# A change to a kernel

A Trainium2 kernel in raw Bass. Each change is traced through the code before it is run; then its result is given, and at the end why.

## The inputs

From the reference program:

~~~python
D_MODEL = 1024
BATCH = 1
SEQ = 256
DEPTH = 2
N_META = 16
BLK = 128
PAD = BLK - N_META
ROPE_THETA = 10000.0
EPS = 1e-6
NEG = -1e30
FOX_HEADS = 8
FOX_DH = 64
MLA_HEADS = 8
MLA_NOPE = 64
MLA_ROPE = 32
MLA_V = 64
MLA_QLORA = 384
MLA_KVLORA = 256
SWA_HEADS = 8
SWA_KV_HEADS = 2
SWA_DH = 64
WINDOW = 128
BRANCH_W = 512
N_BRANCH = 3
SPLIT_SIZES = (
    FOX_HEADS * FOX_DH, FOX_HEADS * FOX_DH, FOX_HEADS * FOX_DH, FOX_HEADS, BRANCH_W,
    MLA_QLORA, MLA_KVLORA, MLA_ROPE, BRANCH_W,
    SWA_HEADS * SWA_DH, SWA_KV_HEADS * SWA_DH, SWA_KV_HEADS * SWA_DH, BRANCH_W,
    N_BRANCH * D_MODEL,
)
N_IN = sum(SPLIT_SIZES)
MIX_W = D_MODEL // 4
N_BRANCH_2 = 4
CHUNK = 64
ROPE_BASE = 10000.0
CONV_K = 4
RET_HEADS = 4
RET_DK = MIX_W // RET_HEADS
RET_DV = MIX_W // RET_HEADS
SSD_HEADS = 4
SSD_P = MIX_W // SSD_HEADS
SSD_N = 128
SSD_GROUPS = 2
SSD_CONV_CH = MIX_W + 2 * SSD_GROUPS * SSD_N
GLA_HEADS = 4
GLA_DK = MIX_W // (2 * GLA_HEADS)
GLA_DV = MIX_W // GLA_HEADS
def setup_inputs(seed=0):
    out = dict(first_inputs(seed))
    for name, value in second_inputs(seed + 1).items():
        if name != "x":
            out[name + "_2"] = value
    return out
def setup_inputs(seed=0):
    import zlib
    import numpy as np
    out = dict(_drawn_inputs(seed))
    spreads = {}
    factors = {'norm_g': 3.106,
     'g_cq': 8.0,
     'g_ckv': 6.299,
     'sinks': 5.607,
     'ret_norm_g_2': 20.437,
     'ssd_conv_b_2': 3.099,
     'ssd_norm_g_2': 11.948,
     'gla_b_alpha_2': 3.5,
     'gla_norm_g_2': 21.0,
     'ml_conv_b_2': 7.532,
     'ml_b_i_2': 64.0,
     'ml_norm_g_2': 22.315,
     'final_norm_g_2': 7.742,
     'ffn_norm_g_2': 6.651}
    for name, (base, spread) in spreads.items():
        noise = np.random.default_rng([zlib.crc32(name.encode()), seed]).standard_normal(out[name].shape)
        drawn = base * np.exp(spread * noise) if base else spread * noise
        out[name] = jnp.asarray(drawn.astype(out[name].dtype))
    for name, factor in factors.items():
        out[name] = (out[name] * factor).astype(out[name].dtype)
    return out
~~~

## The kernel

This version passes the check below. Parts that the changes do not touch are left out, as marked.

~~~python
from contextlib import ExitStack
import numpy as np
import concourse.bass as bass
from concourse import mybir
F32 = mybir.dt.float32
F32R = mybir.dt.float32r
U32 = mybir.dt.uint32
ALU = mybir.AluOpType
ACT = mybir.ActivationFunctionType
AX = mybir.AxisListType
P = 128
D = 1024
KT = D // P
DEPTH = 2
META = 16
# ... lines 16 to 27 left out
LV = [64, 32, 16, 8, 4, 2, 1]
FF = 2816
EXPERTS = 8
NF = FF // P
CAP = 104
# ... lines 33 to 38 stand in the diff
TILES = 3 * UPS
def constants():
    f = np.float32
    cols, parts = {}, []
    def put(name, a):
        full = np.zeros((P, a.shape[1]), f)
        full[:a.shape[0]] = a
        at = sum(x.shape[1] for x in parts)
# ... lines 47 to 76 left out
    first = sum(x.shape[1] for x in parts)
# ... lines 78 to 84 left out
    put("iota", np.tile(np.arange(1, CAP + 1, dtype=f), (P, 1)))
    put("first", np.tile(np.arange(8, 0, -1, dtype=f), (P, 1)))
# ... lines 87 to 92 left out
def build(nc, a, consts, out, events):
    ccols, _, c_shared, c_first = constants()
    with ExitStack() as ctx:
# ... lines 96 to 120 left out
        def carve(*shape):
            n = int(np.prod(shape))
            top[0] += n
            first = top[0] - n
# ... lines 125 to 150 left out
        sq = carve(KT, TA)
        rstd = carve(2, TA)
        eps = carve(4)
# ... lines 154 to 157 left out
        stat = carve(2, 16)
        mark = top[0] = -(-top[0] // 8) * 8
        def const(name, parts=P):
            at, n = ccols[name]
            if at < c_shared:
                return cs[0:parts, at:at + n]
            if at < c_first:
                return cs1[0:parts, at - c_shared:at - c_shared + n]
            return cs2[0:parts, at - c_first:at - c_first + n]
# ... lines 167 to 186 left out
        T = SEQ
# ... lines 188 to 197 left out
        par2 = carve(620)
# ... lines 199 to 217 left out
        for place in (at_xbc, upper):
# ... lines 219 to 226 left out
        ytok = sq.rearrange("p a b -> p (a b)")[:, 0:2 * D].rearrange("p (t d) -> p t d", t=2)
        x2, h2 = x[:, :, META:TA], h[:, :, 0:T]
# ... lines 229 to 246 left out
        raw, raw_r = map(list, zip(*[carve_both(2048) for _ in range(6)]))
        top[0] = mark
        hi_f, hi_r = zip(*[high_places(2048) for _ in range(HI)])
# ... lines 250 to 262 left out
        act_f, act_h = high_places(2, 2 * CAP)
        act_l = high_places(2, 2 * CAP)[1]
        act_e = carve(2, 2 * P)
        gt_r = high_places(T)[1]
        pall_f, pall_r = zip(*[high_places(2, CAP) for _ in range(2)])
        htok_f, htok_h = high_places(2, D)
        htok_l = high_places(2, D)[1]
        route = carve(18, 16)
# ... lines 271 to 277 left out
        passes = route[:, 17, 0:1].bitcast(mybir.dt.int32)
        banks = [ctx.enter_context(nc.psum_tensor(f"bank{i}", [P, 512], F32)) for i in range(8)]
        ACC = banks[0:2]
        SB = banks[2:4]
        TB = banks[4:6]
        XB = banks[6]
        OB = banks[7]
        sems, counts = {}, {}
        value_of = [None]
        def family(name):
            if name not in sems:
                sems[name] = ctx.enter_context(nc.semaphore(name))
                counts[name] = 0
            return sems[name]
        def sig(name, *key, by=1):
            s = family(name)
            counts[name] += by
            new[(name, *key)] = counts[name]
            value_of[0] = s, counts[name]
            return s, by
        def at(name, *key):
            return family(name), events.get((name, *key), 1)
        w_loaded = [family(f"w_loaded{i}") for i in range(NSLOT)]
        block = ctx.enter_context(nc.Block())
        unit = {}
# ... lines 303 to 313 left out
        def full(eng, *name):
            n = unit[name]
            eng.wait_ge(*at(f"acc_full{n % 2}", *name))
            return ACC[n % 2]
        def free(*name):
            n = unit[name]
            s = family(f"acc_free{n % 2}")
            value_of[0] = s, n // 2 + 1
            return s, 1
        def evacuated(*name):
            n = unit[name]
            return family(f"acc_free{n % 2}"), n // 2 + 1
# ... lines 326 to 332 left out
            def settle(self):
                if self.last:
                    self.eng.wait_ge(*self.last)
        pcol, pcol2, param_dmas = {}, {}, []
# ... lines 337 to 339 left out
        def pc(name, i=0, parts=P, at_=0):
            c, par_ = (pcol1[name][0] + i, par1) if name in pcol1 else (pcol2[name][0] + i, par2)
            return par_[at_:at_ + parts, c:c + 1]
# ... lines 343 to 402 left out
        R = [r for l in range(DEPTH) for r in ropes(l)] + [r for l in range(DEPTH) for r in ropes2(l)]
# ... lines 404 to 407 left out
        NORM_SETS = (range(0, 3), range(3, 7))
# ... lines 409 to 465 left out
        YB = [*SB, *TB]
# ... lines 467 to 478 left out
        def mlp(pe, l, total):
            def down(c):
                f0, nf = STEPS[c]
                for F in range(f0, f0 + nf):
# ... lines 483 to 486 left out
                    for j in range(KT):
                        for i, (w_, a_) in enumerate(((high, a_h), (low, a_h), (high, a_l))):
                            ins = pe.matmul(YB[j // 2][:, (j % 2) * T:(j % 2 + 1) * T], w_[:, j * P:(j + 1) * P], a_,
                                            start=(F == 0 and j % 2 == 0 and i == 0), stop=(F == NF - 1 and i == 2),
                                            skip_group_check=True)
                    ins.then_inc(*sig("down_done", F))
            for c, (f0, nf) in enumerate(STEPS):
                for f in range(nf):
# ... lines 495 to 506 left out
                    order = [(m, k, i) for m in range(2) for k in range(KT) for i in range(3)]
                    if F == 0:
                        order = [(m, k, i) for m in range(2) for k in range(KT) for i in (0, 2)] + \
                            [(m, k, 1) for m in range(2) for k in range(KT)]
                    for m, k, i in order:
# ... lines 512 to 514 left out
                        w_, h_, event = ((high, src[0], "h_high"), (high, src[1], "h_ready"), (low, src[0], None))[i]
# ... lines 516 to 526 left out
        def transposes(pe, g):
# ... lines 528 to 532 left out
            p, bank, side = sm[g % 2], TB[g % 2], XB[0:META, 2 * P * (g % 2):2 * P * (g % 2 + 1)]
# ... lines 534 to 569 left out
        def up_tile(g, half):
            return 2 * g + half if g < 2 else 4 + 3 * (g - 2) + half
        def down_tile(d):
            return 3 * d + 6 if d < UPS - 2 else TILES - UPS + d
        def turns(eng, body):
            eng.wait_ge(*at("passes_known"))
            n = eng.value_load(passes[0:1, :], min_val=1, max_val=PASSES)
            with eng.Fori(0, n) as p:
                body(p)
            return n
        def tile_done(p, n):
# ... lines 581 to 617 stand in the diff
                                            start=(t == 0 and part is htok_h), stop=(t == 1 and part is htok_l))
# ... lines 619 to 624 stand in the diff
                                           picked[0:CAP, (4 * j + k) * P:(4 * j + k + 1) * P], const("ident", CAP)[:, 0:CAP])
                    if j:
                        for t in range(2):
                            ins = pe.matmul(OB[0:CAP, 4 * CAP:4 * CAP + 1], pall_f[e % 2][:, t, :],
                                            route[:, 5, 8 * t + e:8 * t + e + 1], start=(t == 0), stop=(t == 1))
                    ins.then_inc(family("m_gathered"), 1)
            def slot_turn(p, e):
                pe.wait_ge(family("m_he"), p * 2 * EXPERTS + min(2 * e + 4, 2 * EXPERTS))
                for t in range(2):
                    ins = pe.transpose(XB[0:CAP, t * P:(t + 1) * P], pall_f[e % 2][:, t, :], const("ident"))
                ins.then_inc(family("m_gt_full"), 1)
            def up(p, g):
# ... lines 637 to 641 left out
                for half in range(2):
# ... lines 643 to 649 left out
                    ins.then_inc(family("m_done"), 1)
            def turn(p, g):
                pe.wait_ge(family("m_hidden"), p * UPS + g + 1)
# ... lines 653 to 656 left out
            def down(p, d):
                e, c = divmod(d, HALF)
                n = down_tile(d)
                pe.wait_ge(family("m_split"), p * TILES + n + 1)
# ... lines 661 to 678 stand in the diff
                    for part in (ye_h, ye_l):
# ... lines 680 to 685 stand in the diff
                for g in range(UPS + 2):
                    e, c = divmod(g, HALF)
                    if g < UPS:
                        up(p, g)
# ... lines 690 to 695 left out
                    if c == 8 and e + 1 < EXPERTS:
                        if e:
                            pe.wait_ge(family("m_added"), p * 4 * EXPERTS + 4 * e)
                        gather(p, e + 1)
                    if c == 9 and e + 1 < EXPERTS:
# ... lines 701 to 726 stand in the diff
            act.wait_ge(*at("top_diff"))
            A(route[:, 7, 0:2], route[:, 6, 0:2], ACT.Exp).then_inc(*sig("top_exp"))
            def high(p, n):
                act.wait_ge(family(f"m_raw{n % RAW}"), p * (16 * TILES // RAW) + 16 * (n // RAW + 1))
                act.wait_ge(*tile_done(p, n - HI))
                cp(hi_r[n % HI], raw[n % RAW]).then_inc(family("m_high"), 1)
            def he_high(p, e, j):
                act.wait_ge(family("m_gathered"), p * 2 * EXPERTS + 2 * e + j + 1)
                cp(he_h[e % 2][:, 4 * j:4 * j + 4, :], (XB, OB)[j][:, 0:4 * CAP].rearrange("p (k c) -> p k c", k=4))\
                    .then_inc(family("m_he_high"), 1)
            def picked_out(p, e):
                for j in range(2):
                    act.wait_ge(family("m_picked"), p * 2 * EXPERTS + 2 * e + j + 1)
                    cp(picked[0:CAP, 512 * j:512 * j + 512], (XB, OB)[j][0:CAP, :]).then_inc(family("m_picked_out"), 1)
            def expert_in(p, e):
                he_high(p, e, 0)
                he_high(p, e, 1)
# ... lines 744 to 751 stand in the diff
                    e, c = divmod(s, HALF)
                    if c == 3 and e:
                        y_high(p, e - 1)
                    if s < UPS:
# ... lines 756 to 760 left out
                    if s == UPS:
                        high(p, down_tile(UPS - 2))
                        high(p, down_tile(UPS - 1))
                    if 1 <= s <= UPS:
# ... lines 765 to 773 stand in the diff
                        expert_in(p, e + 1)
# ... lines 775 to 783 stand in the diff
            S3, TS, TTn = V.scalar_tensor_tensor, V.tensor_scalar, V.tensor_tensor
            def both(i):
                return route[:, i, :].rearrange("p (t e) -> p t e", t=2)
            lt, eq, oh1, oh2, sel, gate, pos = both(0), both(1), both(2), both(3), both(4), both(5), both(8)
# ... lines 788 to 824 stand in the diff
            st(V.reciprocal(route[:, 13, 0:2], route[:, 12, 0:2]))
            st.settle()
            st(TTn(route[:, 14, 0:2], route[:, 13, 0:2], route[:, 7, 0:2], ALU.mult))
            st.settle()
# ... lines 829 to 845 stand in the diff
                TTn(raw_r[n % RAW], raw[n % RAW], hi_f[n % HI], ALU.subtract).then_inc(family("m_split"), 1)
            def he_low(p, e, j):
                dve.wait_ge(family("m_he_high"), p * 2 * EXPERTS + 2 * e + j + 1)
                if j:
# ... lines 850 to 861 stand in the diff
                    dve.wait_ge(family("m_y_high"), p * 2 * EXPERTS + 2 * e + j + 1)
                    TTn(ye_l[0:CAP, part], SB[j][0:CAP, :], ye_f[0:CAP, part], ALU.subtract).then_inc(family("m_y_low"), 1)
            def add(p, e, r):
# ... lines 865 to 872 stand in the diff
                        y_low(p, e - 1)
                    if s < UPS:
                        low(p, up_tile(s, 0))
                        if s == 0:
# ... lines 877 to 882 left out
                    if 1 <= s <= UPS:
                        g = s - 1
                        dve.wait_ge(family("m_tanh"), p * UPS + g + 1)
                        S3(out=hid[2 + g % 2][0:CAP, 0:T], in0=hid[g % 2][0:CAP, 0:T], scalar=1.0,
                           in1=ACC[g % 2][0:CAP, 0:T], op0=ALU.add, op1=ALU.mult).then_inc(family("m_silu"), 1)
                        dve.wait_ge(family("m_silu"), p * UPS + g + 1)
                        S3(out=act_e[0:CAP, g % 2, :], in0=hid[2 + g % 2][0:CAP, 0:T],
                           scalar=slot_gate[0:CAP, g // HALF % 2:g // HALF % 2 + 1], in1=ACC[g % 2][0:CAP, T:2 * T], op0=ALU.mult, op1=ALU.mult).then_inc(family("m_hidden"), 1)
                    if s >= 2:
                        dve.wait_ge(family("m_act_high"), p * UPS + s - 1)
# ... lines 893 to 896 left out
                    if 4 <= c < 8 and e:
                        add(p, e - 1, c - 4)
                    if c == 4 and e + 1 < EXPERTS:
                        place(p, e + 1)
# ... lines 901 to 915 stand in the diff
                n = unit[name] = len(unit)
                if n >= 2:
# ... lines 918 to 923 stand in the diff
                    ins = pe.matmul(out(bank), lhsT, rhs, start=(i == 0), stop=(i == len(mms) - 1))
                ins.then_inc(*sig(f"acc_full{unit[name] % 2}", *name))
                if chunk is not None:
                    last_use[chunk] = (f"acc_full{unit[name] % 2}", *name)
# ... lines 928 to 935 left out
            def split_pieces(src, kt, c, cuts):
                n, first = len(chunks), len(tiles)
# ... lines 938 to 943 left out
            def gemm3(name, ch, c0, m, operands, out, slots=tuple(range(KT)), key=None, src=(hh, hl), half=None):
                n, first, high, low = ch
# ... lines 946 to 949 left out
                bank = ACC[unit[name] % 2] if half else open_group(name)
                kinds = ((high, src[0], "h_high"), (high, src[1], "h_ready"), (low, src[0], None))
                kt = range(len(slots))
                order = [(k, i) for k in kt for i in range(3)]
                if key is not None:
                    order = [(k, i) for k in kt for i in (0, 2)] + [(k, 1) for k in kt]
                for k, i in order:
                    w_, h_, event = kinds[i]
# ... lines 958 to 970 left out
            def gemm3_two(names, ch, cols, m, lo, n, key, src=(hh, hl), between=None):
                first, high, low = ch[1:]
                tile = max(i for i in range(first, len(tiles)) if tiles[i][1] < cols[1] + m)
                two = [open_group(name) for name in names]
                kinds = ((high, src[0], "h_high"), (low, src[0], None), (high, src[1], "h_ready"))
                for part in ((0, 1), (2,)):
                    if part == (2,) and between:
                        between()
                    for name, bank, c0 in zip(names, two, cols):
# ... lines 980 to 983 left out
                        for k in range(KT):
                            for i in part:
                                w_, h_, event = kinds[i]
# ... lines 987 to 999 left out
            def total(bank, key, acc, n):
# ... lines 1001 to 1010 left out
            for j in range(KT):
                bank = open_group(("xt", j))
# ... lines 1013 to 1147 left out
            for l in range(DEPTH):
# ... lines 1149 to 1208 left out
                bank = open_group(("rt", l))
# ... lines 1210 to 1213 left out
                for t in range(2):
                    bank = open_group(("sxt", l, t))
# ... lines 1216 to 1240 left out
                for n in range(4):
                    for j in range(KT):
# ... lines 1243 to 1246 left out
                        gemm3(("br2", l, n, j // 2), ch, j % 4 * P, P, lambda w_, h_: (w_, h_[:, 0:T]),
                              lambda b: b[:, j % 2 * T:(j % 2 + 1) * T], slots=(0, 1), src=y2_places[n][1:],
                              key=None if j else ("branch2", l, n), half=j % 2)
                        if n < 2 and j % 4 in GATED:
                            gate_units(1)
                for j in range(KT):
# ... lines 1253 to 1282 stand in the diff
                if n >= NSLOT:
                    sp.wait_ge(*at(*last_use[n - NSLOT]))
                for o, k, c, src in chunks[n]:
                    sp.dma_start(wring[n % NSLOT][:, o:o + k * c].rearrange("p (k c) -> p k c", k=k), src)\
                        .then_inc(*sig(f"w_loaded{n % NSLOT}", n, by=16))
            def mlp_step(c):
                f0, nf = STEPS[c]
                if c >= 3:
                    sp.wait_ge(*at("down_done", sum(STEPS[c - 3]) - 1))
                lo, hi = f0 * P, (f0 + nf) * P
                for m, w in enumerate((a["ffn_w1_2"], a["ffn_w3_2"])):
                    sp.dma_start(mring[c % 3][:, 2048 * m:2048 * m + KT * nf * P].rearrange("p (k c) -> p k c", k=KT),
                                 w[0][:, lo:hi].rearrange("(k p) c -> p k c", p=P)).then_inc(*sig(f"mlp_w13_{c % 3}", c, by=16))
# ... lines 1296 to 1306 left out
            for n in range(mid):
# ... lines 1308 to 1313 left out
                if n >= params2_from[0]:
                    for dst, src in later[:6]:
                        sp.dma_start(dst, src, allow_slow_non_contiguous=True)\
                            .then_inc(*sig("mix_gains" if len(later) == len(param_dmas) - n1 else "params2", by=16))
                        later = later[1:]
            assert not later
            sp.wait_ge(*at("mix_done", 0))
            for c in range(12):
                if c == 2:
                    sp.wait_ge(*at("up1", 1))
                    for i in range(2):
                        sp.wait_ge(*at("raw_moved", i))
                mlp_step(c)
            for n in range(mid, len(chunks)):
# ... lines 1328 to 1339 stand in the diff
            pl = Steps(pool, "pool_own")
            pl(pool.memset(eps[:, 0:1], EPS))
            pl.settle()
            pl(pool.memset(eps[:, 1:2], EPS * EPS))
# ... lines 1344 to 1374 left out
        def _(act):
            A, cp = nc.scalar.activation, nc.scalar.copy
# ... lines 1377 to 1381 left out
            def freed_by(i):
                s_, _, _ = tiles[i]
# ... lines 1384 to 1387 left out
            def high_parts(until, done=None):
                while high_no[0] < until and (done is None or freed_by(high_no[0]) <= done):
                    i = high_no[0]
                    high_no[0] += 1
                    s_, c0, c1 = tiles[i]
                    n, kt, c, first = splits[s_]
# ... lines 1394 to 1438 left out
                        raw_tile(("raw", l), raw1, "norm_g0", x, k, TA)
# ... lines 1440 to 1606 left out
            for l in range(DEPTH):
# ... lines 1608 to 1768 left out
                if l == 0:
# ... lines 1770 to 1777 left out
                    for F in range(NF):
# ... lines 1779 to 1783 left out
                        act_high(F)
                        if F + 1 < NF:
                            down_high(F + 1)
                        if F >= NF - 2:
# ... lines 1788 to 1805 stand in the diff
            st = Steps(dve, "dve_own")
            for b in TB:
                st(V.memset(b[0:P, 0:META], 0.0))
            dve.wait_ge(*at("memory_set"))
# ... lines 1810 to 1854 left out
            def low_until(until):
                while low_no[0] < until:
                    i = low_no[0]
                    low_no[0] += 1
                    s_, c0, c1 = tiles[i]
# ... lines 1860 to 1934 left out
                st(V.tensor_tensor_scan(tsc[0:8, 2, :], const("ones", 8)[:, 0:1].broadcast_to((8, TA)),
                                        tsc[0:8, 3, :], 0.0, ALU.mult, ALU.add))
# ... lines 1937 to 2133 left out
                st(V.tensor_tensor_scan(dst, const("ones")[n0:n1_, 0:1].broadcast_to((n1_ - n0, T)), src, 0.0,
                                        ALU.mult, op))
# ... lines 2136 to 2158 left out
            for l in range(DEPTH):
# ... lines 2160 to 2376 left out
                for n in range(4):
                    for j in range(KT // 2):
# ... lines 2379 to 2382 left out
                        two = slice(2 * j, 2 * j + 2)
# ... lines 2384 to 2419 left out
                if l == 0:
# ... lines 2421 to 2447 left out
                    dve.wait_ge(*at("down_done", NF - 1))
                    st(V.tensor_copy(stat[0:1, 0, 14:15], stat[0:1, 0, 13:14]), sig("ffn_done"))
                    for j in range(KT):
                        st(TTn(x2[:, j, :], YB[j // 2][:, (j % 2) * T:(j % 2 + 1) * T], x2[:, j, :], ALU.add),
# ... lines 2452 to 2469 stand in the diff
    from concourse.bass_utils import run_bass_kernel_spmd
    arrays = {name: np.ascontiguousarray(v) for name, v in inputs.items()}
    arrays["consts"] = constants()[1]
    w1, w3, w2 = (arrays.pop(f"moe_w{i}_2")[0] for i in (1, 3, 2))
    moe = np.empty((EXPERTS, HALF, 3, P, 2048), np.float32)
# ... lines 2475 to 2491 left out
~~~

## The check

Each version is built for the chip and then run in the instruction-level simulator with its race detector on. The run must end, and the outputs must be finite and agree with the reference within bounds. A version can fail by a data race, a semaphore race, a deadlock, NaN or inf, wrong values, a read of memory that it has not written, or a refusal by the build. The simulator fills memory that was never written with NaN and refuses most reads of bytes that still belong to an earlier tile.

## Change 1, to the kernel above

~~~diff
--- before.py
+++ after.py
@@ -33,6 +33,7 @@
 PASSES = -(-SEQ // CAP)
 W2B = 384
 RAW = 8
+AHEAD_MOE = 6
 HI = 4
 HALF = NF // 2
 UPS = EXPERTS * HALF
@@ -581,37 +582,39 @@
             return family("m_done"), p * TILES + n + 1 + RAW
         def gained(k):
             return (asc, tsc)[k // 4][:, k % 4, 0:T]
-        token_root, token_scale = route[:, 17, 8:10], route[:, 17, 10:12]
-        def moe_pe(pe, gemm, open_group):
-            two = [open_group(("logit", t)) for t in range(2)]
-            for k in range(KT):
-                pe.wait_ge(*at("gained", k))
-                c = pcol2["router"][0] + 8 * k
+        token_root, token_scale, token_sum = route[:, 17, 8:10], route[:, 17, 10:12], route[:, 17, 12:14]
+        flat_h = h.rearrange("p a b -> p (a b)")
+        gain_row, square_out = flat_h[:, 0:D], [flat_h[:, D + i * T:D + (i + 1) * T] for i in range(4)]
+        def by_bank(v):
+            return v.rearrange("p (a q c) -> p q a c", a=2, q=2)
+        def moe_pe(pe, logit, open_group):
+            def tokens(c):
                 for t in range(2):
-                    ins = pe.matmul(two[t][:, 0:8], gained(k)[:, t * P:(t + 1) * P], par2[:, c:c + 8],
-                                    start=(k == 0), stop=(k == KT - 1))
-                    if k == KT - 1:
-                        ins.then_inc(*sig(f"acc_full{unit['logit', t] % 2}", "logit", t))
+                    for k in range(4):
+                        ins = pe.transpose(YB[2 * t + c][:, k * P:(k + 1) * P], gained(4 * c + k)[:, t * P:(t + 1) * P],
+                                           const("ident"))
+                    ins.then_inc(*sig("htok_full", t, c))
+            tokens(0)
+            logit(KT - 1)
             pe.sem_inc(family("m_done"), 1)
             pe.wait_ge(*at("squares_added", ("ffn", 1), False))
             for t in range(2):
                 ins = pe.matmul(XB[:, t:t + 1], sq[:, 0, t * P:(t + 1) * P], const("ones")[:, 0:1], start=True, stop=True)
             ins.then_inc(*sig("token_sums", 0))
-            for t in range(2):
-                for c in range(2):
-                    for k in range(4):
-                        ins = pe.transpose(YB[2 * t + c][:, k * P:(k + 1) * P], gained(4 * c + k)[:, t * P:(t + 1) * P],
-                                           const("ident"))
-                    ins.then_inc(*sig("htok_full", t, c))
+            tokens(1)
             pe.wait_ge(*at("chosen"))
             sel0, sel1, tri = route[:, 4, 0:8], route[:, 4, 8:16], act_e[:, 0, 0:P]
-            gemm(("place", 0), [(tri, sel0)], lambda b: b[:, 0:8])
-            gemm(("place", 1), [(const("ones"), sel0), (tri, sel1)], lambda b: b[:, 0:8])
-            gemm(("total",), [(const("ones"), sel0), (const("ones"), sel1)], lambda b: b[:, 0:8])
-            pe.wait_ge(*evacuated("total"))
+            bank = open_group(("place",))
+            for i, (c, lhsT, rhs, last) in enumerate(((0, tri, sel0, True), (8, const("ones"), sel0, False), (8, tri, sel1, True),
+                                                      (16, const("ones"), sel0, False), (16, const("ones"), sel1, True))):
+                ins = pe.matmul(bank[:, c:c + 8], lhsT, rhs, start=(i == 0), stop=last, skip_group_check=True)
+            ins.then_inc(*sig(f"acc_full{unit['place',] % 2}", "place"))
+            pe.wait_ge(*evacuated("place"))
             def gather(p, e):
                 pe.wait_ge(family("m_pall"), p * EXPERTS + e + 1)
                 for j in range(2):
+                    if e == 0:
+                        pe.wait_ge(*at("htok_low", 1, j))
                     for t in range(2):
                         for part in (htok_h, htok_l):
                             ins = pe.matmul((XB, OB)[j][0:CAP, :], pall_r[e % 2][:, t, :], part[:, t, 512 * j:512 * j + 512],
@@ -619,6 +622,8 @@
                     ins.then_inc(family("m_picked"), 1)
             def spread(p, e):
                 pe.wait_ge(family("m_picked_out"), p * 2 * EXPERTS + 2 * e + 2)
+                if e == 0:
+                    pe.wait_ge(*at("gates_known"))
                 for j in range(2):
                     for k in range(4):
                         ins = pe.transpose((XB, OB)[j][:, k * CAP:(k + 1) * CAP],
@@ -661,18 +666,23 @@
                 pe.wait_ge(family("m_act"), p * UPS + d + 1)
                 if c == 0 and e:
                     pe.wait_ge(family("m_y_low"), p * 2 * EXPERTS + 2 * e)
-                for f in range(2):
-                    for half in range(2):
-                        at_ = f * D + 512 * half
-                        for i, (a_, w_) in enumerate(((act_h, hi_r[n % HI]), (act_h, raw_r[n % RAW]), (act_l, hi_r[n % HI]))):
-                            ins = pe.matmul(SB[half][0:CAP, :], a_[:, d % 2, f * CAP:(f + 1) * CAP], w_[:, at_:at_ + 512],
-                                            start=(c == 0 and f == 0 and i == 0),
-                                            stop=(c == HALF - 1 and f == 1 and i == 2))
+                halves = [(f, half) for f in range(2) for half in range(2)]
+                if c == HALF - 1:
+                    halves.sort(key=lambda v: v[1])
+                for f, half in halves:
+                    at_ = f * D + 512 * half
+                    for i, (a_, w_) in enumerate(((act_h, hi_r[n % HI]), (act_h, raw_r[n % RAW]), (act_l, hi_r[n % HI]))):
+                        ins = pe.matmul(SB[half][0:CAP, :], a_[:, d % 2, f * CAP:(f + 1) * CAP], w_[:, at_:at_ + 512],
+                                        start=(c == 0 and f == 0 and i == 0),
+                                        stop=(c == HALF - 1 and f == 1 and i == 2))
+                    if c == HALF - 1 and (f, half) == (1, 0):
+                        ins.then_inc(family("m_half"), 1)
                 ins.then_inc(family("m_done"), 1)
             def scatter(p, e, r):
                 if r == 0:
                     pe.wait_ge(family("m_gt"), p * EXPERTS + e + 1)
-                    pe.wait_ge(family("m_y_low"), p * 2 * EXPERTS + 2 * e + 2)
+                if r % 2 == 0:
+                    pe.wait_ge(family("m_y_low"), p * 2 * EXPERTS + 2 * e + r // 2 + 1)
                 if r >= 2:
                     pe.wait_ge(family("m_added"), p * 4 * EXPERTS + 4 * e + r - 1)
                 for j in range(2):
@@ -680,6 +690,13 @@
                         ins = pe.matmul((XB, OB)[r % 2][:, j * T:(j + 1) * T], part[0:CAP, (2 * r + j) * P:(2 * r + j + 1) * P],
                                         gt_r[0:CAP, :], start=(part is ye_h), stop=(part is ye_l))
                 ins.then_inc(family("m_scattered"), 1)
+            def turn_out(p, r):
+                pe.wait_ge(family("m_added"), p * 4 * EXPERTS + 4 * (EXPERTS - 1) + r + 1)
+                for t in range(2):
+                    for j in range(2):
+                        c = r // 2 * T + j * P
+                        ins = pe.transpose(YB[2 * t + r % 2][:, c:c + P], x2[:, 2 * r + j, t * P:(t + 1) * P], const("ident"))
+                    ins.then_inc(family("m_out_full"), 1)
             def body(p):
                 gather(p, 0)
                 spread(p, 0)
@@ -701,26 +718,40 @@
                         spread(p, e + 1)
                     if c == 10:
                         slot_turn(p, e)
-                for r in range(4):
+                for r in range(3):
                     scatter(p, EXPERTS - 1, r)
-                pe.wait_ge(family("m_added"), p * 4 * EXPERTS + 4 * EXPERTS)
+                turn_out(p, 0)
+                scatter(p, EXPERTS - 1, 3)
+                for r in range(1, 4):
+                    turn_out(p, r)
+                pe.wait_ge(family("m_out_sums"), p + 1)
+                pe.wait_ge(family("m_out_gained"), p * 4 + 4)
             turns(pe, body)
         def moe_sync(sp):
+            order = {}
+            for g in range(UPS):
+                order.update({up_tile(g, half): (g, half) for half in range(2)})
+                order[down_tile(g)] = g, 2
+            def load(p, n):
+                s_, j = order[n % TILES]
+                sp.wait_ge(family("m_done"), p * TILES + n + 1)
+                sp.dma_start(raw[n % RAW], a["moe"][s_ // HALF, s_ % HALF, j]).then_inc(family(f"m_raw{n % RAW}"), 16)
             def body(p):
-                for g in range(UPS + 2):
-                    parts = [(g, half) for half in range(2)] if g < UPS else []
-                    for s_, j in parts + ([(g - 2, 2)] if g >= 2 else []):
-                        n = up_tile(s_, j) if j < 2 else down_tile(s_)
-                        sp.wait_ge(family("m_done"), p * TILES + n + 1)
-                        sp.dma_start(raw[n % RAW], a["moe"][s_ // HALF, s_ % HALF, j]).then_inc(family(f"m_raw{n % RAW}"), 16)
-            turns(sp, body)
+                for n in range(AHEAD_MOE, TILES + AHEAD_MOE):
+                    load(p, n)
+            for n in range(AHEAD_MOE):
+                load(0, n)
+            sp.wait_ge(*at("logits"))
+            sp.dma_start(gain_row, a["final_norm_g_2"].rearrange("(r d) -> r d", r=1).broadcast_to((P, D)))\
+                .then_inc(*sig("gain_row", by=16))
+            return turns(sp, body)
         def moe_act(act):
             A, cp = nc.scalar.activation, nc.scalar.copy
             act.wait_ge(*at("token_sums", 0))
             A(token_root, XB[:, 0:2], ACT.Sqrt, bias=eps[:, 0:1], scale=1.0 / D).then_inc(*sig("token_root", 0))
             act.wait_ge(*at("token_scale", 0))
-            for t in range(2):
-                for c in range(2):
+            for c in range(2):
+                for t in range(2):
                     act.wait_ge(*at("htok_full", t, c))
                     A(htok_h[:, t, 512 * c:512 * c + 512], YB[2 * t + c][:, :], ACT.Identity, scale=token_scale[:, t:t + 1])\
                         .then_inc(*sig("htok_high", t, c))
@@ -744,8 +775,11 @@
                 A(slot_gate[0:CAP, e % 2:e % 2 + 1], OB[0:CAP, 4 * CAP:4 * CAP + 1], ACT.Copy, scale=0.5)\
                     .then_inc(family("m_slot_gate"), 1)
             def y_high(p, e):
-                act.wait_ge(*tile_done(p, down_tile(HALF * e + HALF - 1)))
                 for j in range(2):
+                    if j:
+                        act.wait_ge(*tile_done(p, down_tile(HALF * e + HALF - 1)))
+                    else:
+                        act.wait_ge(family("m_half"), p * EXPERTS + e + 1)
                     cp(ye_h[0:CAP, 512 * j:512 * j + 512], SB[j][0:CAP, :]).then_inc(family("m_y_high"), 1)
             def body(p):
                 for s in range(UPS + 2):
@@ -765,9 +799,6 @@
                         act.wait_ge(*tile_done(p, up_tile(s - 1, 1)))
                         A(hid[(s - 1) % 2][0:CAP, 0:T], ACC[(s - 1) % 2][0:CAP, 0:T], ACT.Tanh, scale=0.5)\
                             .then_inc(family("m_tanh"), 1)
-                    if c == 0 and e:
-                        act.wait_ge(family("m_gt_full"), p * EXPERTS + e)
-                        cp(gt_r[0:CAP, :], XB[0:CAP, 0:T]).then_inc(family("m_gt"), 1)
                     if c == 9 and e + 1 < EXPERTS:
                         picked_out(p, e + 1)
                     if c == 10 and e + 1 < EXPERTS:
@@ -775,9 +806,20 @@
                     if s >= 2:
                         act.wait_ge(family("m_turned"), p * UPS + s - 1)
                         cp(act_h[:, s % 2, :], TB[s % 2][:, 0:2 * CAP]).then_inc(family("m_act_high"), 1)
+                        if c == 0 and e:
+                            act.wait_ge(family("m_gt_full"), p * EXPERTS + e)
+                            cp(gt_r[0:CAP, :], XB[0:CAP, 0:T]).then_inc(family("m_gt"), 1)
                         if s < UPS:
                             high(p, down_tile(s - 2))
                 y_high(p, EXPERTS - 1)
+                for r in range(4):
+                    for t in range(2):
+                        if r >= 2:
+                            act.wait_ge(family("m_out_squares"), p * 8 + 2 * r + t - 3)
+                        act.wait_ge(family("m_out_full"), p * 8 + 2 * r + t + 1)
+                        A(square_out[2 * (r % 2) + t], YB[2 * t + r % 2][:, r // 2 * T:r // 2 * T + T], ACT.Square,
+                          accum_out=route[:, 16, 4 * t + r:4 * t + r + 1]).then_inc(family("m_out_squares"), 1)
+                act.wait_ge(family("m_out_sums"), p + 1)
             turns(act, body)
         def moe_dve(dve, st):
             V = nc.vector
@@ -788,37 +830,55 @@
             m1, m2, dd, fm = route[:, 9, 0:2], route[:, 10, 0:2], route[:, 6, 0:2], route[:, 11, 0:2]
             def wide(v):
                 return v.unsqueeze(2).broadcast_to((P, 2, 8))
+            dve.wait_ge(*at("logits"))
+            st.settle()
+            st(V.tensor_copy(lt, OB[:, 0:16].rearrange("p (t e) -> p t e", t=2)))
+            def first_max(best, onehot):
+                st.settle()
+                st(V.tensor_reduce(best, lt, AX.X, ALU.max))
+                st.settle()
+                st(TTn(eq, lt, wide(best), ALU.is_equal))
+                st.settle()
+                for t in range(2):
+                    st(TTn(eq[:, t, :], eq[:, t, :], const("first"), ALU.mult))
+                st.settle()
+                st(V.tensor_reduce(fm, eq, AX.X, ALU.max))
+                st.settle()
+                st(TTn(onehot, eq, wide(fm), ALU.is_equal))
+                st.settle()
+            first_max(m1, oh1)
+            st(TS(act_e[:, 0, 0:P], const("segmask")[:, 0:P], 0.0, None, ALU.is_equal))
             dve.wait_ge(*at("token_root", 0))
             st(V.reciprocal(token_scale, token_root), sig("token_scale", 0))
-            st.settle()
-            for t in range(2):
-                b = full(dve, "logit", t)
-                st(TS(lt[:, t, :], b[:, 0:8], token_scale[:, t:t + 1], None, ALU.mult), free("logit", t))
-            def first_max(best, onehot):
-                st.settle()
-                st(V.tensor_reduce(best, lt, AX.X, ALU.max))
-                st.settle()
-                st(TTn(eq, lt, wide(best), ALU.is_equal))
-                st.settle()
-                for t in range(2):
-                    st(TTn(eq[:, t, :], eq[:, t, :], const("first"), ALU.mult))
-                st.settle()
-                st(V.tensor_reduce(fm, eq, AX.X, ALU.max))
-                st.settle()
-                st(TTn(onehot, eq, wide(fm), ALU.is_equal))
-                st.settle()
-            first_max(m1, oh1)
             st(S3(out=lt, in0=oh1, scalar=NEG, in1=lt, op0=ALU.mult, op1=ALU.add))
             first_max(m2, oh2)
-            st(TTn(dd, m2, m1, ALU.subtract), sig("top_diff"))
-            st(TS(act_e[:, 0, 0:P], const("segmask")[:, 0:P], 0.0, None, ALU.is_equal))
             st(TTn(sel, oh1, oh2, ALU.add), sig("chosen"))
-            for t in range(2):
-                for c in range(2):
+            st(TTn(dd, m2, m1, ALU.subtract))
+            st.settle()
+            st(TTn(dd, dd, token_scale, ALU.mult), sig("top_diff"))
+            def tokens_low(c):
+                for t in range(2):
                     part = slice(512 * c, 512 * c + 512)
                     dve.wait_ge(*at("htok_high", t, c))
                     st(S3(out=htok_l[:, t, part], in0=YB[2 * t + c][:, :], scalar=token_scale[:, t:t + 1],
-                          in1=htok_f[:, t, part], op0=ALU.mult, op1=ALU.subtract))
+                          in1=htok_f[:, t, part], op0=ALU.mult, op1=ALU.subtract), sig("htok_low", t, c))
+            def place(p, e):
+                if e >= 2:
+                    dve.wait_ge(family("m_gt_full"), p * EXPERTS + e - 1)
+                for t in range(2):
+                    ins = TS(pall_r[e % 2][:, t, :], const("iota"), pos[:, t, e:e + 1], None, ALU.is_equal)
+                ins.then_inc(family("m_pall"), 1)
+            tokens_low(0)
+            b = full(dve, "place")
+            st(V.tensor_reduce(route[:, 15, 0:1], b[:, 16:24], AX.X, ALU.max))
+            st(TTn(pos, sel, b[:, 0:16].rearrange("p (t e) -> p t e", t=2), ALU.mult), free("place"))
+            st.settle()
+            st(TS(route[:, 15, 1:2], route[:, 15, 0:1], CAP + 0.5, 1.0, ALU.is_gt, ALU.add))
+            st(TS(route[:, 15, 2:3], route[:, 15, 0:1], 2 * CAP + 0.5, None, ALU.is_gt))
+            st.settle()
+            st(TTn(passes, route[:, 15, 1:2], route[:, 15, 2:3], ALU.add), sig("passes_known"))
+            place(0, 0)
+            tokens_low(1)
             dve.wait_ge(*at("top_exp"))
             st(TS(route[:, 12, 0:2], route[:, 7, 0:2], 1.0, None, ALU.add))
             st.settle()
@@ -829,17 +889,8 @@
             st(TTn(gate, oh1, wide(route[:, 13, 0:2]), ALU.mult))
             st(TTn(eq, oh2, wide(route[:, 14, 0:2]), ALU.mult))
             st.settle()
-            st(TTn(gate, gate, eq, ALU.add))
-            for t in range(2):
-                b = full(dve, "place", t)
-                st(TTn(pos[:, t, :], sel[:, t, :], b[:, 0:8], ALU.mult), free("place", t))
-            b = full(dve, "total")
-            st(V.tensor_reduce(route[:, 15, 0:1], b[:, 0:8], AX.X, ALU.max), free("total"))
-            st.settle()
-            st(TS(route[:, 15, 1:2], route[:, 15, 0:1], CAP + 0.5, 1.0, ALU.is_gt, ALU.add))
-            st(TS(route[:, 15, 2:3], route[:, 15, 0:1], 2 * CAP + 0.5, None, ALU.is_gt))
-            st.settle()
-            st(TTn(passes, route[:, 15, 1:2], route[:, 15, 2:3], ALU.add), sig("passes_known"))
+            st(TTn(gate, gate, eq, ALU.add), sig("gates_known"))
+            dve.wait_ge(*at("gain_row"))
             assert PASSES == 3
             def low(p, n):
                 dve.wait_ge(family("m_high"), p * TILES + n + 1)
@@ -850,12 +901,6 @@
                     dve.wait_ge(family("m_slot_gate"), p * EXPERTS + e + 1)
                 TTn(he_l[e % 2][:, 4 * j:4 * j + 4, :], (XB, OB)[j][:, 0:4 * CAP].rearrange("p (k c) -> p k c", k=4),
                     he_f[e % 2][:, 4 * j:4 * j + 4, :], ALU.subtract).then_inc(family("m_he"), 1)
-            def place(p, e):
-                if e >= 2:
-                    dve.wait_ge(family("m_gt_full"), p * EXPERTS + e - 1)
-                for t in range(2):
-                    ins = TS(pall_r[e % 2][:, t, :], const("iota"), pos[:, t, e:e + 1], None, ALU.is_equal)
-                ins.then_inc(family("m_pall"), 1)
             def y_low(p, e):
                 for j in range(2):
                     part = slice(512 * j, 512 * j + 512)
@@ -865,8 +910,11 @@
                 dve.wait_ge(family("m_scattered"), p * 4 * EXPERTS + 4 * e + r + 1)
                 v = x2[:, 2 * r:2 * r + 2, :]
                 TTn(v, (XB, OB)[r % 2][:, :].rearrange("p (j c) -> p j c", j=2), v, ALU.add).then_inc(family("m_added"), 1)
+            def out_gained(p, r):
+                dve.wait_ge(family("m_out_squares"), p * 8 + 2 * r + 1)
+                TTn(ytok[:, 0, r * T:(r + 1) * T], YB[r % 2][:, r // 2 * T:r // 2 * T + T], gain_row[:, r * T:(r + 1) * T],
+                    ALU.mult).then_inc(family("m_out_gained"), 1)
             def body(p):
-                place(p, 0)
                 for s in range(UPS + 2):
                     e, c = divmod(s, HALF)
                     if c == 3 and e:
@@ -901,15 +949,20 @@
                     if c == 10 and e + 1 < EXPERTS:
                         he_low(p, e + 1, 0)
                         he_low(p, e + 1, 1)
-                y_low(p, EXPERTS - 1)
-                for r in range(4):
-                    add(p, EXPERTS - 1, r)
                 dve.wait_ge(family("m_gt_full"), p * EXPERTS + EXPERTS)
                 TS(pos, pos, -float(CAP), None, ALU.add).then_inc(family("m_moved"), 1)
                 dve.wait_ge(family("m_moved"), p + 1)
-            n = turns(dve, body)
-            dve.wait_ge(family("m_added"), n * (EXPERTS * 4))
-            V.memset(route[:, 16, 1:2], 0.0).then_inc(*sig("moe_added"))
+                place(p + 1, 0)
+                y_low(p, EXPERTS - 1)
+                add(p, EXPERTS - 1, 0)
+                for r in range(1, 4):
+                    add(p, EXPERTS - 1, r)
+                    out_gained(p, r - 1)
+                out_gained(p, 3)
+                dve.wait_ge(family("m_out_squares"), p * 8 + 8)
+                V.tensor_reduce(token_sum, route[:, 16, 0:8].rearrange("p (t r) -> p t r", t=2), AX.X, ALU.add)\
+                    .then_inc(family("m_out_sums"), 1)
+            turns(dve, body)
         @block.tensor
         def _(pe):
             def open_group(name):
@@ -918,6 +971,14 @@
                     old = next(k for k, v in unit.items() if v == n - 2)
                     pe.wait_ge(*evacuated(*old))
                 return ACC[n % 2]
+            def logit(k):
+                pe.wait_ge(*at("gained", k))
+                c = pcol2["router"][0] + 8 * k
+                for t in range(2):
+                    ins = pe.matmul(OB[:, 8 * t:8 * t + 8], gained(k)[:, t * P:(t + 1) * P], par2[:, c:c + 8],
+                                    start=(k == 0 and t == 0), stop=(k == KT - 1), skip_group_check=True)
+                if k == KT - 1:
+                    ins.then_inc(*sig("logits"))
             def gemm(name, mms, out, chunk=None):
                 bank = open_group(name)
                 for i, (lhsT, rhs) in enumerate(mms):
@@ -1253,30 +1314,19 @@
                     if j % 2 == 0:
                         ch = split_chunk(a["w_out_2"], l, j * P, (j + 2) * P)
                     feat3(("wo2", l, j), ch, j % 2 * P, P, T, key=None if j else ("merged2", l))
+                    if l and not j:
+                        pe.sem_inc(family("m_done"), AHEAD_MOE)
+                    if l and j:
+                        logit(j - 1)
                 phase_end.append(len(tiles))
                 if l:
-                    pe.sem_inc(family("m_done"), RAW - 1)
+                    pe.sem_inc(family("m_done"), RAW - 1 - AHEAD_MOE)
                 if l == 0:
                     chunks_before_ffn[0] = len(chunks)
                     splits_before_ffn[0] = len(splits)
                     mlp(pe, l, total)
                 else:
-                    moe_pe(pe, gemm, open_group)
-            for k in range(KT):
-                if k % 4 == 0:
-                    pe.wait_ge(*at(("act_squares", "dve_squares")[k // 4]))
-            for t in range(2):
-                for k in range(KT):
-                    ins = pe.matmul(XB[:, t:t + 1], sq[:, k, t * P:(t + 1) * P], const("ones")[:, 0:1],
-                                    start=(k == 0), stop=(k == KT - 1))
-            ins.then_inc(*sig("token_sums", 1))
-            for c in range(2):
-                pe.wait_ge(*at(("act_gained", "dve_gained")[c]))
-                for t in range(2):
-                    for k in range(4):
-                        ins = pe.transpose(YB[2 * t + c][:, k * P:(k + 1) * P], h2[:, 4 * c + k, t * P:(t + 1) * P],
-                                           const("ident"))
-                    ins.then_inc(*sig("y_turned", t, c))
+                    moe_pe(pe, logit, open_group)
         @block.sync
         def _(sp):
             def ring_chunk(n):
@@ -1328,12 +1378,15 @@
                 if n < mid + 2:
                     sp.wait_ge(*at("up1", NF - 2 + n - mid))
                 ring_chunk(n)
-            moe_sync(sp)
-            for t in range(2):
-                for c in range(2):
-                    sp.wait_ge(*at(("act_scaled", "dve_scaled")[t], c))
-                    sp.dma_start(out[0, t * P:(t + 1) * P, 512 * c:512 * c + 512], ytok[:, t, 512 * c:512 * c + 512])\
-                        .then_inc(*sig("out_stored", by=16))
+            passes_done = moe_sync(sp)
+            for i in range(2):
+                sp.wait_ge(*at("act_scaled", i))
+                sp.dma_start(out[0, 0:P, 512 * i:512 * i + 512], ytok[:, 0, 512 * i:512 * i + 512])\
+                    .then_inc(*sig("out_stored", by=16))
+                sp.wait_ge(*at("dve_scaled", i))
+                for n in range(3 * i, 3 * i + 3):
+                    sp.wait_ge(family(f"m_raw{n}"), passes_done * (16 * TILES // RAW) + 16)
+                sp.dma_start(by_bank(out[0, P:2 * P, :])[:, i], by_bank(ytok[:, 1, :])[:, i]).then_inc(*sig("out_stored", by=16))
             sp.wait_ge(*at("out_stored"))
         @block.gpsimd
         def _(pool):
@@ -1788,18 +1841,11 @@
                             act.wait_ge(*at("up1", F))
                             high_parts(phase_end[DEPTH] + 2 * (F - NF + 3))
             moe_act(act)
-            st(A(stat[0:1, 1, 14:15], eps[0:1, 0:1], ACT.Sqrt))
-            act.wait_ge(*at("moe_added"))
-            st(A(sq[:, 0:4, 0:T], x2[:, 0:4, :], ACT.Square), sig("act_squares"))
-            for k in range(4):
-                st(A(h2[:, k, :], x2[:, k, :], ACT.Identity, scale=pc("final_g2", k)), sig("act_gained") if k == 3 else None)
-            act.wait_ge(*at("token_sums", 1))
-            st(A(token_root, XB[:, 0:2], ACT.Sqrt, bias=eps[:, 0:1], scale=1.0 / D), sig("token_root", 1))
+            st(A(token_root, token_sum, ACT.Sqrt, bias=eps[:, 0:1], scale=1.0 / D), sig("token_root", 1))
             act.wait_ge(*at("token_scale", 1))
             for c in range(2):
-                act.wait_ge(*at("y_turned", 0, c))
-                st(A(ytok[:, 0, 512 * c:512 * c + 512], YB[c][:, :], ACT.Identity, scale=token_scale[:, 0:1]),
-                   sig("act_scaled", c))
+                part = ytok[:, 0, 512 * c:512 * c + 512]
+                st(A(part, part, ACT.Identity, scale=token_scale[:, 0:1]), sig("act_scaled", c))
         @block.vector
         def _(dve):
             V = nc.vector
@@ -2452,18 +2498,13 @@
                            sig("mlp_added", 0, j))
                 else:
                     moe_dve(dve, st)
-            dve.wait_ge(*at("moe_added"))
-            st(TTn(sq[:, 4:8, 0:T], x2[:, 4:8, :], x2[:, 4:8, :], ALU.mult), sig("dve_squares"))
-            for k in range(4, KT):
-                st(TS(h2[:, k, :], x2[:, k, :], pc("final_g2", k), None, ALU.mult),
-                   sig("dve_gained") if k == KT - 1 else None)
             dve.wait_ge(*at("token_root", 1))
             st(V.reciprocal(token_scale, token_root), sig("token_scale", 1))
             st.settle()
-            for c in range(2):
-                dve.wait_ge(*at("y_turned", 1, c))
-                st(TS(ytok[:, 1, 512 * c:512 * c + 512], YB[2 + c][:, :], token_scale[:, 1:2], None, ALU.mult),
-                   sig("dve_scaled", c))
+            for q in range(2):
+                st(S3(out=by_bank(ytok[:, 1, :])[:, q], in0=YB[2 + q][:, :].rearrange("p (a c) -> p a c", a=2),
+                      scalar=token_scale[:, 1:2], in1=by_bank(gain_row)[:, q], op0=ALU.mult, op1=ALU.mult),
+                   sig("dve_scaled", q))
         return new
 def kernel(**inputs):
     import concourse.bacc as bacc
~~~

### Trace

1. The hunks, in order.
- Constant `AHEAD_MOE = 6`.
- `moe_pe` head: `token_sum`, `gain_row`, `square_out` (views of `h`); logits move to `OB[:, 0:16]`; the `place` groups merge into one `ACC` bank.
- `gather`, `spread`: waits on `htok_low`, `gates_known`.
- `down`, `scatter`, `y_high`: new `m_half`, split `m_y_low` waits.
- `turn_out`: `x2` into `YB`, `m_out_full`; new body tail.
- `moe_sync`: loads run 6 ahead; `gain_row` DMA.
- `moe_act`: `gt_r` copy moved; Squares, `m_out_squares`.
- `moe_dve`: routing reordered, `place(p + 1, 0)` at body end, `out_gained`, `m_out_sums`.
- `logit` inside the `wo2` loop; `m_done` pre-increment split.
- Kernel tail: scaling and stores rewritten.

2. Weight stream. `HALF = 11`, `UPS = 88`, `TILES = 264`. `m_done` gets 6 + 1 + 1 = 8 = `RAW` before the loop, as before. `order` covers 0..263: up tiles 0..3, then 4,5,7,8,...,259,260; down tiles 6,9,...,261,262,263.
`load(p, n)` waits for `264p + n + 1`. Tile n-8 done gives n-8+1+8 = n+1, so the slot is free. Loads 264..269 wait for 265..270; a pass ends at 272, reachable. Slot 264 % 8 = 0, so these are tiles 0..5 of the next pass. `m_raw0` after pass 0 plus the prefetch is 528 + 16, which `high(1, 0)` waits for and the tail waits for as `passes_done * 528 + 16` on slots 0..5.
The first six loads need `m_done` 1..6, given after `wo2` j = 0. Sync also reaches them only after its last `ring_chunk`. What else occupies `raw` slots 0..5 then is in lines left out.

3. Logits. `logit(0..6)` runs inside the loop and `logit(7)` after `tokens(0)`. Only k = 0, t = 0 has `start`. The Trainium skill (PSUM — Partial Sum Buffer) states that this clears the written-bits of the whole bank, and later matmuls overwrite where the bit is clear. Columns 8:16 therefore overwrite at k = 0 and accumulate afterwards. `tokens(0)` needs `gained` 0..3, waited in `logit(0..3)`; `tokens(1)` follows `logit(7)`. The same idiom gives `place` columns 0:8, 8:16, 16:24 the right sums. The vector engine reads `OB` after `logits`; the next write, `gather`, waits on `m_pall`, which comes later on that engine.
Scaling: `token_scale` is positive, so the arg-max is unchanged, and `dd` is multiplied by it before the Exp. The producer of `gained` is left out.

4. `gain_row` lies in `h[0:1024]` flat and is written after `logits`. It is read after `dve.wait_ge(*at("gain_row"))`. `square_out` covers 1024..2048, disjoint from it. The readers of `h` before `logits` are left out.

5. `m_half`. At c = 10 the order is (0,0), (1,0), (0,1), (1,1); `m_half` sits on the last `SB[0]` matmul. Scalar then reads `SB[0]` while PE writes `SB[1]`, a different bank. `y_low` j waits `m_y_high` 2e+j+1. `scatter` r = 0,1 read `ye` columns 0:512 after `m_y_low` 2e+1; r = 2,3 read 512:1024 after 2e+2. These match.

6. Moved `gt_r` copy. With e ≥ 1, c = 0 means s ≥ 11, so the `s >= 2` guard holds; at s = 88 it waits for `m_gt_full` 8, given at g = 87. PE waits for `m_gt` only in `scatter`, later than the `turn` the copy now follows. No cycle arises.

7. `place(p + 1, 0)` writes `pall_r[0]` after `m_gt_full` 8p+8, beyond `slot_turn(6)`, its last reader, and after `m_moved`. `m_pall`: one before the loop, seven in the body, one at the end, so 8p+9 matches `gather(p+1, 0)`. Before the loop, `pos` is settled ahead of `place(0, 0)`.

8. Which banks does the tail use? `YB` is `SB0, SB1, TB0, TB1`. `turn_out(p, r)` writes `YB[r % 2]` (t = 0) and `YB[2 + r % 2]` (t = 1), columns `r // 2 * 256` onward. r = 0 and r = 2 share banks `SB0`, `TB0`; r = 1 and r = 3 share `SB1`, `TB1`.
First writes: `turn_out(0)` waits for `m_added` 29, after `y_low` j = 0 read `SB0`. `turn_out(1)` waits for 30; `add(7, 1)` follows both `y_low` reads on the vector queue, and `scatter(2)` waited on `m_y_low` 16. Those writes are ordered.

9. Readers in pass 0. Scalar Square (r, t) waits `m_out_full` 2r+t+1. `out_gained(r)` waits `m_out_squares` 2r+1, which is Square (r, 0), then reads `YB[r % 2]`. The vector order is add0, add1, og0, add2, og1, add3, og2, og3.

10. Does `turn_out(2)` wait for the readers of its banks? Its only wait is `m_added` 31, from add2.
- `SB0`: og0 precedes add2 on the vector queue and waited on Square (0,0), so both reads of columns 0:256 come first.
- `TB0`: Square (0,1) reads `TB0[:, 0:256]` on all partitions and raises `m_out_squares` to 2. Before add2 the vector engine waited for 1 only; og1, which waits for 3, comes after add2. PE has no wait on `m_out_squares`. So the transposes into `TB0[:, 256:512]` are unordered against Square (0,1).
- `turn_out(3)` waits `m_added` 32. Before add3 comes og1, with `m_out_squares` 3, covering Squares (0,0), (0,1), (1,0). Square (1,1) reads `TB1[:, 0:256]` and raises it to 4. The write of `TB1[:, 256:512]` is unordered against it.
The columns are disjoint, but the Trainium skill (PSUM — Partial Sum Buffer) warns that two engines in one bank and quadrant collide even at disjoint columns, and that guards go by bank. The ordering is missing in every pass, whatever the timing.

11. Scalar against vector. Square (2,0) reads `SB0[:, 256:512]` after `m_out_full` 5, which follows add2 and so og0. Square (3,0) follows add3 and so og1. og2 waits 5, og3 waits 7, each after the Square on its bank. `square_out` reuse waits 2r+t-3: (2,0) waits 1, (3,1) waits 4, the earlier writer of that view.

12. End of pass and tail. `token_sum` waits for 8 Squares; columns `4t + r` match the `(t r)` view. PE waits `m_out_sums` and `m_out_gained` 4p+4 before the next pass. Features: r covers 256r..256r+256. `by_bank` index q, a gives a·512 + q·256, and `YB[2+q]` column block a holds r = 2a+q, the same features. Scalar scales `ytok[:, 0]` after `m_out_sums`, which follows og3. The last `S3` has one PSUM tensor input, within the limit of one. `ytok` overlays `sq`, whose last PE read is signalled by `token_sums`, long before.

13. Weighing. Semaphore counts, PSUM flags and output layout agree. The printed lines leave two PE writes unordered against scalar reads in the same bank: `turn_out(2)` against Square (0,1) in `TB0`, met first, then `turn_out(3)` against Square (1,1) in `TB1`. In time the Square may well finish earlier, so a detector going by bytes or by actual overlap could stay silent. The early `raw` loads cannot be judged from the printed lines. The forecast is a PSUM bank conflict in the first pass.

Verdict before the run: it fails with a data race (chance of passing: 42 in 100).

### Result

The version failed with a data race.

~~~text
PsumBankConflict: PSUM bank conflict (core 0): PE WRITE(bank4) and the earlier Activation READ(bank4) both use PSUM bank 4, partitions 0-31, and nothing orders them: the earlier instruction is Activation instruction #1788 and engine PE is only synchronized with Activation instructions through #1787.
Prior Instruction I-24238 : ACT Activation wait:S[m_out_full]>=R[Activation_tmp_22674] out=[dt.float32@mem_low_set+13760:[[16832, 128], [1, 256]], dt.float32@mem_low_set+11748:[[16832, 128], [1, 1]]] in=[dt.float32@bank4_set:[[512, 128], [1, 256]], 0, 1, 0] func=ActivationFunctionType.Square  update:S[m_out_squares]++1
Current Instruction I-17616 :  PE Matmult out=[dt.float32@bank4_set+256:[[512, 128], [1, 128]]] in=[dt.float32@mem_high_set+4900:[[36367, 128], [1, 128]], dt.float32@mem_high_set+1232:[[36367, 128], [1, 128]]] start_tensor_calc=True stop_tensor_calc=True is_transpose=True tile_size=(128, 128) tile_position=(0, 0) 
~~~

## Trying a fix

Step 10 found it. `bank4` is `TB0`; Activation #1788 is Square (0,1), reading 256 columns; the PE write at offset 256 is `turn_out(p, 2)`. #1787, Square (0,0), is covered through `out_gained(0)`. `turn_out(p, 3)` has the same gap; both need `m_out_squares` 2r-2.

~~~diff
--- before.py
+++ after.py
@@ -693,4 +693,6 @@
             def turn_out(p, r):
                 pe.wait_ge(family("m_added"), p * 4 * EXPERTS + 4 * (EXPERTS - 1) + r + 1)
+                if r >= 2:
+                    pe.wait_ge(family("m_out_squares"), p * 8 + 2 * r - 2)
                 for t in range(2):
                     for j in range(2):
~~~

For r = 2 and 3 the waits ask for 8p+2 and 8p+4, so both Squares on the reused banks come first. Those Squares need only `m_out_full` 2 and 4 of the pass, given by `turn_out` 0 and 1, so no cycle arises. Later increments follow the counted ones on the scalar queue. The main risk is a fault the first hid, perhaps around the early `raw` loads or in the tail. Chance of passing: 70 in 100.

The patched version passed the check.

The run confirms that the check passes with both new waits in `turn_out`; the patched version was not run on a chip. The patch cures the fault and keeps the change. Neither the wait at r = 2 nor that at r = 3 was tested alone. As the wait stands before `for t in range(2)`, it also orders the `YB[r % 2]` transposes after the t = 1 Square, an overlap that could be kept by waiting only at t = 1.

## Why change 1 failed

The Trainium skill (PSUM — Partial Sum Buffer) gives the rule: two engines that access one bank and quadrant at the same time collide, even at disjoint columns, so guards go by bank and quadrant. Before the change each `YB` bank of the closing transposes was filled once, signalled by `y_turned` and then read, with no second write behind the reader. On a chip an overlap in time would raise `PSUM_COLLISION` and could corrupt the squares and so the final norm.

The trace in hindsight. The forecast was right, and step 10 decided it. The doubt in step 13, that the detector might go by bytes or by actual overlap, is settled: it reports an unordered pair in one bank and quadrant although the columns are disjoint. The second fault, `turn_out(3)` against Square (1,1), was not run alone; the patched version does not have it, since its wait reaches 8p + 4. Steps 2, 3 and 4 rested in part on left-out lines; the patched version keeps the printed lines they traced, and the check raised nothing there.

To carry over. When a change packs several results into one PSUM bank, list for each later access every earlier access by another engine to that bank in the same quadrants. Check that a wait chain orders the two, since disjoint columns do not separate them.
